# A change to a kernel

A Trainium2 kernel in raw Bass. Each change is traced through the code before it is run; then its result is given, and at the end why.

## The inputs

From the reference program:

~~~python
D_MODEL = 1024
BATCH = 1
SEQ = 512
DEPTH = 1
RET_HEADS = 4
RET_DK = 128
RET_DV = 256
RET_CHUNK = 128
DIFF_HEADS = 4
DIFF_DK = 128
DIFF_DV = 256
Q_BLOCK = 128
ROPE_THETA = 10000.0
N_GROUPS = 4
EXPERTS_PER_GROUP = 8
N_EXPERTS = 32
TOP_K = 2
D_EXPERT = 512
MOE_BLOCK = 128
EPS = 1e-6
RET_QK = 512
RET_V = 1024
DIFF_QK = 1024
DIFF_V = 1024
IN_OFFSETS = (512, 1024, 2048, 3072, 4096, 5120, 6144, 7168)
D_IN = 8192
CHUNK = 64
D_MIX = D_MODEL
ATTN_HEADS = 8
ATTN_KV_HEADS = 2
HEAD_DIM = 64
ATTN_GROUP = ATTN_HEADS // ATTN_KV_HEADS
WINDOW = 128
WIN_CHUNKS = WINDOW // CHUNK
BAND = (WIN_CHUNKS + 1) * CHUNK
D_ATTN = ATTN_HEADS * HEAD_DIM
D_KV = ATTN_KV_HEADS * HEAD_DIM
POOL_WINDOWS = (2, 4, 8, 16)
POOL_GROUPS = len(POOL_WINDOWS)
D_POOL = D_MIX - D_ATTN
POOL_GROUP_DIM = D_POOL // POOL_GROUPS
D_IN_2 = D_ATTN + 2 * D_KV + D_POOL
REL_BUCKETS = 32
REL_MAX_DIST = 128
PEER_KEYS = 128
PEER_EXPERTS = PEER_KEYS * PEER_KEYS
PEER_HEADS = 8
PEER_TOPK = 16
def setup_inputs(seed=0):
    out = dict(first_inputs(seed))
    for name, value in second_inputs(seed + 1).items():
        if name != "x":
            out[name + "_2"] = value
    return out
def setup_inputs(seed=0):
    import zlib
    import numpy as np
    out = dict(_drawn_inputs(seed))
    spreads = {}
    factors = {'lam_q1': 3.571,
     'lam_k1': 4.196,
     'lam_q2': 3.612,
     'lam_k2': 2.946,
     'diff_norm': 4.716,
     'b_router_group': 16.313,
     'b_router_expert': 4.253,
     'norm_final': 2.711,
     'norm1_g_2': 4.753,
     'q_norm_g_2': 8.0,
     'k_norm_g_2': 8.0,
     'attn_sinks_2': 8.0,
     'pool_scale_2': 14.675,
     'norm2_g_2': 64.0,
     'rel_bias_2': 4.399}
    for name, (base, spread) in spreads.items():
        noise = np.random.default_rng([zlib.crc32(name.encode()), seed]).standard_normal(out[name].shape)
        drawn = base * np.exp(spread * noise) if base else spread * noise
        out[name] = __import__('jax').numpy.asarray(drawn.astype(out[name].dtype))
    for name, factor in factors.items():
        out[name] = (out[name] * factor).astype(out[name].dtype)
    return out
~~~

## The kernel

This version passes the check below. Parts that the changes do not touch are left out, as marked.

~~~python
from contextlib import ExitStack
import concourse.bass as bass
from concourse import mybir
F32 = mybir.dt.float32
F32R = mybir.dt.float32r
I32 = mybir.dt.int32
U32 = mybir.dt.uint32
ACT = mybir.ActivationFunctionType
ALU = mybir.AluOpType
AX = mybir.AxisListType
P = 128
T = 512
TT = T // P
D = 1024
DC = D // P
# ... lines 16 to 20 left out
SLAB = 4096
# ... lines 22 to 41 left out
S_IN2 = S_MOE + 3 * EXPERTS
S_OUT2 = S_IN2 + 3
# ... lines 44 to 51 left out
        self.sem, self.n = sem, 0
# ... lines 53 to 85 left out
        src = m.weights[s] if isinstance(s, int) else m.weights[bass.ds(s, 1)].rearrange("a p n -> (a p) n")
# ... lines 87 to 96 left out
def act_high(m, act, s, j, slot):
    first_block = isinstance(s, int) and s < S_MOE
    if j % 2 == 0:
        act.wait_ge(m.half_loaded[j // 2], s * 16 + (16 if first_block else 16 * (S_MOE + 2 - S_IN2)))
    if first_block:
        if s >= 1:
            act.wait_ge(m.products, 4 * s + j - 3)
    elif j == 0 and (not isinstance(s, int) or s >= S_IN2 + 2):
        act.wait_ge(m.products, 4 * s - 4)
    w = SLAB // 4
    act.activation(m.high[:, slot, j * w:(j + 1) * w], m.half_slab[:, j // 2, (j % 2) * w:(j % 2 + 1) * w],
                   ACT.Copy).then_inc(m.highs, 1)
def pool_low(m, pool, s, slot, quarters=range(4)):
    w = SLAB // 4
    for j in quarters:
        pool.wait_ge(m.highs, split_number(s) + (j + 1))
        pool.tensor_tensor(m.low[:, slot, j * w:(j + 1) * w], m.half_slab[:, j // 2, (j % 2) * w:(j % 2 + 1) * w],
                           m.high[:, slot, j * w:(j + 1) * w].bitcast(F32), ALU.subtract).then_inc(m.lows, 1)
def split_ahead(m, nc, block, first, last, begun=False):
    @block.sync
    def _(sp):
        load_halves(m, sp, first + (1 if begun else 2), min(last + 3, S_MOE))
    @block.gpsimd
    def _(pool):
        if begun:
            pool_low(m, pool, first, 0, (1, 2, 3))
        for s in range(first + 1, min(last + 2, S_MOE)):
            pool_low(m, pool, s, 0)
# ... lines 125 to 150 left out
def split_acts(m, act, dve, source, high, low, counts, ahead=0):
# ... lines 152 to 157 left out
def stage_opening(nc, m, h):
    squares_sem, total, root, scaled = m.norm_sems
    n0 = m.norms
    m.norms += 1
    high, low = h
    with ExitStack() as own:
        sb = lambda name, shape, dt=F32: own.enter_context(nc.sbuf_tensor("op_" + name, shape, dt))
# ... lines 165 to 174 left out
        rstd = sb("rstd", [P, T])
# ... lines 176 to 178 left out
        work = sb("work", [P, DC, T])
        b_ada, raw = m.b_ada, m.raw
# ... lines 181 to 186 left out
        constants, angles, sines, c_acted, shift_mm, shift_ready, rounded = (
            m.sem(f"op_{v}") for v in ("constants", "angles", "sines", "c_acted", "shift_mm", "shift", "rounded"))
        block = own.enter_context(nc.Block(no_gpsimd_drain=True))
# ... lines 190 to 213 left out
        def _(pool):
            pool.wait_ge(rel_in, 32)
            pool.wait_ge(m.c_ready, 1)
            pool.tensor_copy(rel_wide[:, :, :], bcast(rel[:, :], 2, P)).then_inc(rel_widened, 1)
            pool_low(m, pool, 0, 0, (0,))
# ... lines 219 to 272 left out
        def _(dve):
# ... lines 274 to 314 left out
            for k in range(DC):
                dve.scalar_tensor_tensor(out=work[:, k, :], in0=m.xT[:, k, :], scalar=m.scale[:, 0, k:k + 1],
                                         in1=rstd[:, :], op0=ALU.mult, op1=ALU.mult).then_inc(scaled, 1)
# ... lines 318 to 322 left out
def modulate(m, dve, first, until, v, at):
    chain = lambda instruction: m.chain(dve, instruction)
# ... lines 325 to 411 stand in the diff
        straight = own.enter_context(nc.sbuf_tensor(name + "_straight", [P, T], F32))
        crossed = own.enter_context(nc.sbuf_tensor(name + "_crossed", [P, T], F32))
        block = own.enter_context(nc.Block(no_gpsimd_drain=True))
# ... lines 415 to 417 left out
        def _(pe):
            for s, _, _ in rotated:
                pe_features(m, pe, s, acts)
            for s, _ in values:
                pe_tokens(m, pe, s, acts)
        @block.vector
        def _(dve):
            chain = lambda instruction: m.chain(dve, instruction)
            for s, dst, chunk in rotated:
                for j in range(4):
                    m.wait_product(dve, s, j)
                    acc = m.bank[j]
                    dve.tensor_tensor(straight[:, :], acc[:, :], m.rot_cos[:, :], ALU.mult)
                    dve.tensor_tensor(crossed[0:half, :], acc[half:P, :], m.rot_sin[half:P, :], ALU.mult)
                    chain(dve.tensor_tensor(crossed[half:P, :], acc[0:half, :], m.rot_sin[0:half, :], ALU.mult))
                    chain(dve.tensor_tensor(dst[:, chunk + j, :], straight[:, :], crossed[:, :], ALU.add))
                    dve.sem_inc(m.emptied, 1)
        @block.scalar
        def _(act):
            if begun:
                for j in (2, 3):
                    act_high(m, act, rotated[0][0], j, 0)
            for s, _, _ in rotated:
                for j in range(4):
                    act_high(m, act, s + 1, j, 0)
            m.wait_emptied(act, 4 * len(rotated))
            for s, column in values:
                for j in range(4):
                    act_high(m, act, s + 1, j, 0)
                m.wait_product(act, s, 3)
                for j in range(TT):
                    act.activation(vals[:, j, column:column + 512], m.bank[j][:, :], ACT.Copy).then_inc(m.emptied, 1)
# ... lines 450 to 460 left out
def stage_retention(nc, m, qT, kT, vals, roT):
    with ExitStack() as own:
        sb = lambda name, shape: own.enter_context(nc.sbuf_tensor(name, shape, F32))
        decay = sb("decay", [P, HEADS, T])
        probs = sb("ret_probs", [P, 2, TT, T])
        squares = sb("ret_sq", [P, 2, T])
# ... lines 467 to 471 left out
        s.decay, s.scores, s.weighted, s.out_ready, s.squares, s.total, s.root, s.normed = (
            m.sem(f"ret_{x}") for x in ("decay", "scores", "weighted", "out", "squares", "total", "root", "normed"))
        block = own.enter_context(nc.Block(no_gpsimd_drain=True))
# ... lines 475 to 478 left out
        def _(sp):
            sp.dma_start(decay[:, :, :], m.dram.decay).then_inc(s.decay, 16)
            for i, a in enumerate(m.dram.lams):
                sp.dma_start(lam_in[:, i, :], a.to_broadcast([P, P])).then_inc(lam_loaded, 16)
# ... lines 483 to 509 left out
        def _(act):
            for h in range(HEADS):
                head_norm_act(m, act, o_banks[h % 2], ss_bank, squares, std, h, s)
            act.wait_ge(lam_ready, 1)
            act.activation(lam_e[:, :], lam_s[:, :], ACT.Exp).then_inc(lam_exp, 1)
# ... lines 515 to 548 left out
def stage_linear(nc, m, name, jobs, source=None, modulates=False):
    m.begin(jobs[0][0])
    gates = {"times_silu": ACT.Silu, "sigmoid": ACT.Sigmoid}
    with ExitStack() as own:
        gate = own.enter_context(nc.sbuf_tensor(name + "_gate", [P, 2, T], F32))
        gate_ready, gate_used, g0 = m.gate_ready, m.gate_used, m.gates
        final, f0 = m.tile_final, m.finals
        high_count, low_count = m.acts_high, m.acts_low
        block = own.enter_context(nc.Block(no_gpsimd_drain=True))
        tiles = [(job, j) for job in jobs for j in range(4)]
        h0 = m.act_splits
        first, last = jobs[0][0], jobs[-1][0]
# ... lines 561 to 566 left out
        def _(sp):
            def ada_half(t):
                if t >= 2:
                    sp.wait_ge(m.ada_used, t - 1)
                sp.dma_start(ada[:, t % 2, :], m.dram.w_ada[2 + t // 2][:, (t % 2) * 2 * D:(t % 2 + 1) * 2 * D]
                             ).then_inc(m.ada_loaded[1 + t % 2], 16)
            if modulates:
                sp.dma_start(c_act[:, :], m.dram.c.to_broadcast([P, D])).then_inc(m.ada_loaded[0], 16)
            for i, s in enumerate(range(first + 2, last + 3)):
                for t in range(4 * i, 4 * i + 4):
                    if modulates and t < MOD_TILES:
                        ada_half(t)
                if s < S_MOE:
                    load_halves(m, sp, s, s + 1)
        @block.gpsimd
        def _(pool):
            for s in range(first + 1, min(last + 2, S_MOE)):
                pool_low(m, pool, s, 0)
        @block.tensor
        def _(pe):
            for s, acts, needed, _, _, _ in jobs:
                if needed:
                    pe.wait_ge(low_count, h0 + needed)
                pe_features(m, pe, s, acts)
# ... lines 591 to 666 left out
        sb = lambda name, shape: own.enter_context(nc.sbuf_tensor(name, shape, F32))
# ... lines 668 to 670 left out
        squares = sb("diff_sq", [P, 2, T])
# ... lines 672 to 676 left out
        block = own.enter_context(nc.Block(no_gpsimd_drain=True))
# ... lines 678 to 805 left out
    squares, total, root, scaled = m.norm_sems
# ... lines 807 to 809 left out
        sb = lambda name, shape, dt=F32: own.enter_context(nc.sbuf_tensor("rt_" + name, shape, dt))
        rstd = sb("rstd", [P, T])
# ... lines 812 to 840 left out
        rows = sb("rows", [P, 2, D])
        loads, shifted, lg, gx_ready, gx_done, hot_ready, ranked, placed, table, turned, rows_ready, cleared, named = (
            m.sem(f"rt_{x}") for x in ("loads", "shifted", "lg", "gx_ready", "gx_done", "hot", "ranked", "placed", "table",
                                       "turned", "rows", "cleared", "named"))
        rows_out = [m.sem(f"rt_rows_out{i}") for i in range(2)]
        block = own.enter_context(nc.Block(no_gpsimd_drain=True))
# ... lines 847 to 850 left out
        def _(sp):
            sp.dma_start(w_r[:, :, :], d.w_router).then_inc(loads, 16)
            sp.dma_start(b_r[:, :], d.b_router.to_broadcast([P, 36])).then_inc(loads, 16)
            load_first_expert(m, sp)
            for t in range(TT):
                sp.wait_ge(rows_ready, 2 * (t + 1))
                sp.dma_start(d.h_rows[t * P:(t + 1) * P, :], rows[:, t % 2, :]).then_inc(rows_out[t % 2], 16)
# ... lines 858 to 1034 left out
def stage_experts(nc, m):
# ... lines 1036 to 1039 left out
    with ExitStack() as own:
        sb = lambda name, shape, dt=F32: own.enter_context(nc.sbuf_tensor("moe_" + name, shape, dt))
# ... lines 1042 to 1052 left out
        block = own.enter_context(nc.Block(no_gpsimd_drain=True))
# ... lines 1054 to 1073 left out
        def _(sp):
            for p in range(2, COUNT):
                for h in range(2):
                    if p >= 3:
                        sp.wait_ge(m.lows, slabs_before(p - 3) + 2 * h + 2)
                    sp.dma_start(raw(p, h), m.weights[slab_at[p]][:, h * half:(h + 1) * half]).then_inc(m.moe_loaded[p % 3][h], 16)
            e = sp.value_load(m.steer[0:1, 0:1], min_val=0, max_val=EXPERTS - 1)
            for i in range(2):
                sp.wait_ge(m.lows, slabs_before(COUNT + i - 3) + 4)
                sp.dma_start(m.over_w[i], m.weights[bass.ds(e * 3 + (S_MOE + i), 1)].rearrange("a p n -> (a p) n")
                             ).then_inc(m.over_gu[0], 16)
# ... lines 1085 to 1171 left out
        def _(act):
            def highs(p):
# ... lines 1174 to 1178 left out
            def turned(i):
# ... lines 1180 to 1218 left out
        def _(dve):
            def low(p, h):
                part = slice(h * half, (h + 1) * half)
# ... lines 1222 to 1224 left out
            def turned(i):
                for n in range(2):
                    part = slice(n * F, (n + 1) * F)
# ... lines 1228 to 1244 left out
            for i in range(E):
# ... lines 1246 to 1249 left out
                low(at_down(i), 0)
                hidden_low(i)
                low(at_down(i), 1)
                if i + 1 < E:
                    low(at_up(i + 1), 0)
# ... lines 1255 to 1305 stand in the diff
    units = [(t, half) for t in range(TT) for half in range(2)]
# ... lines 1307 to 1315 stand in the diff
        q_std, less_sinks = sb("q_std", [P, TT * H]), sb("less_sinks", [P, H])
        sq = sb("sq", [P, 4, T])
        d_pool = sq
        run, tail = sb("run", [P, 2, T]), sb("tail", [P, 16])
# ... lines 1320 to 1356 stand in the diff
        @block.gpsimd
        def _(pool):
            for x in range(TILES):
                pool.wait_ge(highs, x + 1)
                if x >= SLOTS_AHEAD:
                    pool.wait_ge(done, x - SLOTS_AHEAD + 1)
                pool.tensor_tensor(low[:, x % SLOTS_AHEAD, :], raw[:, x % RING, :], high[:, x % SLOTS_AHEAD, :].bitcast(F32),
                                   ALU.subtract).then_inc(lows, 1)
        @block.tensor
        def _(pe):
            def part(x, bank, ks, first, last):
# ... lines 1368 to 1394 left out
            def output(u):
                t, half = units[u]
                first = first_key(t) // P
# ... lines 1398 to 1415 left out
            def fill(u):
                if u < 4:
# ... lines 1418 to 1421 left out
                    part(POOL_TILE + u, m.bank[7], range(DC), 0, DC - 1).then_inc(done, 1)
                elif u < 6:
                    pooling(2 * (u - 4))
                else:
                    pe.wait_ge(pooled_low, 4)
# ... lines 1427 to 1436 stand in the diff
                for j in range(4):
                    mm = part(j, m.bank[j], (k,), 0, DC - 1)
                    if k == DC - 1:
                        mm.then_inc(done, 1)
            part(K_TILE, m.bank[6], range(DC), 0, DC - 1).then_inc(done, 1)
            part(V_TILE, m.bank[7], range(DC), 0, DC - 1).then_inc(done, 1)
# ... lines 1443 to 1448 stand in the diff
                                   start=True, stop=True)
            mm.then_inc(q_sums, 1)
            pe.wait_ge(v_turned, 1)
            for t in range(TT):
                mm = pe.transpose(m.bank[7][:, t * P:(t + 1) * P], vT[:, t * P:(t + 1) * P], m.ident)
# ... lines 1454 to 1475 left out
        def _(act):
# ... lines 1477 to 1489 left out
            def outs_high(u):
# ... lines 1491 to 1493 left out
                act.activation(x_high[r:r + HD, 0:4, t * P:(t + 1) * P],
                               m.bank[6][r:r + HD, :].rearrange("p (h q) -> p h q", q=P), ACT.Copy).then_inc(out_high, 1)
            def pooling_high(g):
# ... lines 1497 to 1508 stand in the diff
            for x in range(4, 8):
                split(x)
            for j in range(4):
                act.wait_ge(done, j + 1)
                act.activation(sq[:, j, :], m.bank[j][:, :], ACT.Square).then_inc(q_squares, 1)
            act.wait_ge(done, K_TILE + 1)
            act.activation(k_sq[:, :], m.bank[6][:, :], ACT.Square).then_inc(k_squared, 1)
# ... lines 1516 to 1526 left out
            for u, (t, half) in enumerate(units):
# ... lines 1528 to 1534 left out
                first = first_key(t) // P
# ... lines 1536 to 1554 left out
        def _(dve):
# ... lines 1556 to 1559 left out
            def shift(u):
# ... lines 1561 to 1595 left out
            def average(g):
                window = 2 << g
                dve.wait_ge(pool_sb, g + 1)
                src, step, a = poolT[:, g, :], 1, 0
                while step < window:
                    dve.tensor_copy(run[:, a, 0:step], src[:, 0:step])
                    chain(dve.tensor_tensor(run[:, a, step:T], src[:, step:T], src[:, 0:T - step], ALU.add))
                    src = run[:, a, :]
# ... lines 1604 to 1606 left out
                chain(dve.scalar_tensor_tensor(out=d_pool[:, g, :], in0=src, scalar=1.0 / window, in1=poolT[:, g, :],
                                               op0=ALU.mult, op1=ALU.subtract))
                chain(dve.tensor_tensor(d_pool[:, g, 0:16], tail[:, :], poolT[:, g, 0:16], ALU.subtract))
                dve.sem_inc(averaged, 1)
            def pooling_low(g):
# ... lines 1612 to 1626 stand in the diff
            dve.wait_ge(loads, 16 * (H + 1))
            chain(dve.tensor_tensor(bias[:, :, :], bias[:, :, :],
                                    bcast(m.const[:, C_MASK:C_MASK + BAND], 1, H), ALU.add))
            for j in range(4):
                dve.wait_ge(q_squares, j + 1)
                dve.tensor_copy(qT[:, j, :], m.bank[j][:, :]).then_inc(q_copied, 1)
            dve.wait_ge(k_root, 1)
# ... lines 1634 to 1659 left out
def stage_peer(nc, m, h, xT):
    H, K, N = PH, TOPK, PK
    RING, ROWS_AHEAD = 4, 5
# ... lines 1663 to 1675 left out
    squares, total, root, scaled = m.norm_sems
# ... lines 1677 to 1682 left out
    def adds_by(v):
# ... lines 1684 to 1690 stand in the diff
            pb = lambda name, shape, dt=F32: part.enter_context(nc.sbuf_tensor("pe_" + name, shape, dt))
            work, rstd = pb("work", [P, DC, T]), pb("rstd", [P, T])
        with ExitStack() as part:
            pb = lambda name, shape, dt=F32: part.enter_context(nc.sbuf_tensor("pe_" + name, shape, dt))
            sc = pb("sc", [P, TT, 2 * H, N])
        with ExitStack() as part:
            pb = lambda name, shape, dt=F32: part.enter_context(nc.sbuf_tensor("pe_" + name, shape, dt))
# ... lines 1698 to 1700 left out
        with ExitStack() as part:
            pb = lambda name, shape, dt=F32: part.enter_context(nc.sbuf_tensor("pe_" + name, shape, dt))
            cand, cand2 = pb("cand", [P, H, K * K]), pb("cand2", [P, H, K * K])
        with ExitStack() as part:
            pb = lambda name, shape, dt=F32: part.enter_context(nc.sbuf_tensor("pe_" + name, shape, dt))
            coef_high0, coef_low0 = pb("coef_high", [P, 4, DENSE], F32R), pb("coef_low", [P, 4, DENSE], F32R)
        hot = sb("hot", [P, 2, 2, HOT, N])
        with ExitStack() as part:
            pb = lambda name, shape, dt=F32: part.enter_context(nc.sbuf_tensor("pe_" + name, shape, dt))
            subkeys, q = pb("subkeys", [P, 2 * H, N]), pb("q", [P, 2, T])
        rows = sb("rows", [P, ROWS_AHEAD, D])
        with ExitStack() as part:
            pb = lambda name, shape, dt=F32: part.enter_context(nc.sbuf_tensor("pe_" + name, shape, dt))
            sums = pb("sums", [P, 2, D])
# ... lines 1715 to 1729 left out
        raw_in = [m.sem(f"pe_raw{i}") for i in range(RING)]
# ... lines 1731 to 1741 left out
        block = own.enter_context(nc.Block(no_gpsimd_drain=True))
# ... lines 1743 to 1750 left out
        def _(sp):
            for g in range(CHUNKS):
                if g >= RING:
                    wait_low(sp, g - RING)
                if g < V0:
                    src = m.weights[S_WQ + g // 4][:, (g % 4) * D:(g % 4 + 1) * D]
                else:
                    first = 4 * v_slab((g - V0) // 4) + g % 4
                    src = d.v_rows[first * P:(first + 1) * P, :]
# ... lines 1760 to 2159 left out
def stage_overflow(nc, m):
    F = 512
    with ExitStack() as own:
        sb = lambda name, shape, dt=F32: own.enter_context(nc.sbuf_tensor("ov_" + name, shape, dt))
        xT = sb("xT", [P, D])
# ... lines 2165 to 2172 left out
        xt_mm, xt_sb, gu, gated, hid_ready, hidt_mm, hidt_sb, y_mm, y_sb, y_out = (
            m.sem(f"ov_{v}") for v in ("xt_mm", "xt_sb", "gu", "gated", "hid", "hidt_mm", "hidt_sb", "y_mm", "y_sb", "y_out"))
        block = own.enter_context(nc.Block(no_gpsimd_drain=True))
        d = m.dram
        def each(engine, body):
            number = engine.value_load(m.steer[0:1, OVER:OVER + 1], min_val=0, max_val=OVER)
            for b in range(OVER):
                with engine.If(number > b):
# ... lines 2181 to 2186 stand in the diff
                    if b == 0 and i < 2:
                        continue
                    if b >= 2 and i < 2:
                        sp.wait_ge(gu, 2 * (b - 2) + i + 1)
                    elif b >= 2:
                        sp.wait_ge(y_mm, b - 1)
                    sp.dma_start(w[b % 2][i], m.weights[bass.ds(e * 3 + (S_MOE + i), 1)].rearrange("a p n -> (a p) n")
                                 ).then_inc((gu_in if i < 2 else down_in)[b % 2], 16)
            each(sp, body)
# ... lines 2196 to 2247 left out
        def _(act):
            def turned(b):
# ... lines 2250 to 2264 left out
        def _(dve):
            def body(b):
                dve.wait_ge(gated, b + 1)
                dve.wait_ge(gu, 2 * b + 2)
                if b >= 1:
                    dve.wait_ge(hidt_mm, b)
                dve.tensor_tensor(hid[:, :], gate[:, :], m.bank[1][:, :], ALU.mult).then_inc(hid_ready, 1)
                dve.wait_ge(y_mm, b + 1)
                if b >= 1:
                    dve.wait_ge(y_out, 16 * b)
                for half in range(2):
                    dve.tensor_copy(y[:, half * F:(half + 1) * F], m.bank[2 + half][:, :]).then_inc(y_sb, 1)
            each(dve, body)
def program(nc, d):
    with ExitStack() as ctx:
        m = Names()
        m.dram = d
        m.weights = d.weights
        held = lambda name: ctx.enter_context(nc.semaphore(name))
        m.sem = lambda name: nc.alloc_semaphore(name=name)
        keep = lambda name, shape, dt=F32: ctx.enter_context(nc.sbuf_tensor(name, shape, dt))
        m.psum = ctx.enter_context(nc.psum_tensor("psum", [P, 8, 512], F32))
        m.bank = [m.psum[:, i, :] for i in range(8)]
        m.tile_final, m.finals = held("tile_final"), 0
        m.acts_high, m.acts_low, m.act_splits = held("acts_high"), held("acts_low"), 0
        m.half_loaded = [held(f"half_loaded{i}") for i in range(4)]
        m.highs, m.lows = held("slab_highs"), held("slab_lows")
        m.products = held("products")
        m.chain = Chain(held("vector_order"))
        m.emptied, m.emptied_after = held("banks_emptied"), 0
        m.gate_ready, m.gate_used, m.gates = held("gate_ready"), held("gate_used"), 0
        m.norm_sems, m.norms = [held(f"norm_{x}") for x in ("squares", "total", "root", "scaled")], 0
        m.const = keep("const", [P, C_END])
        m.ident = m.const[:, C_IDENT:C_IDENT + P]
        m.ones = m.const[:, C_ONES:C_ONES + P]
        m.halves = m.const[:, C_HALVES:C_HALVES + P]
        m.causal = m.const[:, C_CAUSAL:C_CAUSAL + P]
        m.before = m.const[:, C_BEFORE:C_BEFORE + P]
        m.vec = keep("vec", [P, 5, DC])
# ... lines 2304 to 2306 left out
        m.mod = keep("mod", [P, 48])
        m.b_ada, m.raw = keep("b_ada", [P, 48]), keep("mod_raw", [P, 48])
        m.ada_loaded, m.ada_used, m.c_ready = [held(f"ada_loaded{i}") for i in range(3)], held("ada_used"), held("c_ready")
        m.scale = keep("scale", [P, 2, DC])
        m.eps = keep("eps", [P, 1])
# ... lines 2312 to 2314 left out
        m.pair_w = keep("pair_w", [P, 2, TT])
        m.steer = keep("steer", [P, 8], I32)
        m.xT = keep("xT", [P, DC, T])
        xT = m.xT
        before_stages = nc.snapshot_sems()
        with ExitStack() as first:
# ... lines 2321 to 2349 left out
            with ExitStack() as parts:
                do = [parts.enter_context(nc.sbuf_tensor(name, [P, DC, T], F32R)) for name in ("do_high", "do_low")]
                other = parts.enter_context(nc.sbuf_tensor("diff_gate", [P, DC, T], F32))
                stage_linear(nc, m, "mix_out", [
                    (S_GD, h, 0, "sigmoid", (other, 0), None), (S_GD + 1, h, 0, "sigmoid", (other, 4), None),
                    (S_DO, do, DC, "add_times", (merged, 0, other), h),
# ... lines 2356 to 2367 stand in the diff
        m.spare_slab = hT[:, :, :].rearrange("p c t -> p (c t)")
        m.over_w = [m.half_slab[:, 2 * i:2 * i + 2, :].rearrange("p a n -> p (a n)") for i in range(2)]
        m.moe_loaded = [[m.sem(f"moe_loaded{i}_{h}") for h in range(2)] for i in range(3)]
        m.over_gu, m.over_x_in = [[m.sem(f"over_{x}{i}") for i in range(2)] for x in ("gu", "x")]
# ... lines 2372 to 2384 stand in the diff
    import concourse.bacc as bacc
    from concourse.bass_utils import run_bass_kernel_spmd
# ... lines 2387 to 2414 left out
    weights = np.stack(slabs)
# ... lines 2416 to 2479 left out
    d.y_rows = scratch("y_rows", (2 * T, D))
# ... lines 2481 to 2488 left out
~~~

## The check

Each version is built for the chip and then run in the instruction-level simulator with its race detector on. The run must end, and the outputs must be finite and agree with the reference within bounds. A version can fail by a data race, a semaphore race, a deadlock, NaN or inf, wrong values, a read of memory that it has not written, or a refusal by the build. The simulator fills memory that was never written with NaN and refuses most reads of bytes that still belong to an earlier tile.

## Change 1, to the kernel above

~~~diff
--- before.py
+++ after.py
@@ -325,87 +325,6 @@
     chain(dve.tensor_tensor(m.mod[:, first:until], m.raw[:, first:until], m.b_ada[:, first:until], ALU.add))
     chain(dve.tensor_scalar(m.raw[:, 0:8], m.mod[:, at:at + 8], 1.0, None, ALU.add))
     chain(dve.tensor_tensor(m.scale[:, v, :], m.raw[:, 0:8], m.vec[:, v, :], ALU.mult))
-def stage_norm(nc, m, name, src, dst, scale, work=None):
-    work = dst if work is None else work
-    squares, total, root, scaled = m.norm_sems
-    n = m.norms
-    m.norms += 1
-    with ExitStack() as own:
-        rstd = own.enter_context(nc.sbuf_tensor(name + "_rstd", [P, T], F32))
-        block = own.enter_context(nc.Block(no_gpsimd_drain=True))
-        @block.scalar
-        def _(act):
-            for k in range(DC):
-                act.activation(work[:, k, :], src[:, k, :], ACT.Square).then_inc(squares, 1)
-            act.wait_ge(total, n + 1)
-            act.activation(rstd[:, :], m.bank[4][:, :], ACT.Sqrt, bias=m.eps[:, :], scale=1.0 / D).then_inc(root, 1)
-        @block.tensor
-        def _(pe):
-            for k in range(DC):
-                pe.wait_ge(squares, n * DC + k + 1)
-                mm = pe.matmul(m.bank[4][:, :], m.ones, work[:, k, :], start=(k == 0), stop=(k == DC - 1))
-            mm.then_inc(total, 1)
-        @block.vector
-        def _(dve):
-            dve.wait_ge(root, n + 1)
-            m.chain(dve, dve.reciprocal(rstd[:, :], rstd[:, :]))
-            for k in range(DC):
-                dve.scalar_tensor_tensor(out=dst[:, k, :], in0=src[:, k, :], scalar=scale[:, k:k + 1],
-                                         in1=rstd[:, :], op0=ALU.mult, op1=ALU.mult).then_inc(scaled, 1)
-def stage_norm_split(nc, m, name, src, dst, scale, shift=None, first=None):
-    squares, total, root, scaled = m.norm_sems
-    n = m.norms
-    m.norms += 1
-    high, low = dst
-    with ExitStack() as own:
-        rstd = own.enter_context(nc.sbuf_tensor(name + "_rstd", [P, T], F32))
-        work = own.enter_context(nc.sbuf_tensor(name + "_work", [P, DC, T], F32))
-        rounded = m.sem(name + "_rounded")
-        block = own.enter_context(nc.Block(no_gpsimd_drain=True))
-        @block.sync
-        def _(sp):
-            if first is not None:
-                load_halves(m, sp, first, first + 2)
-        @block.gpsimd
-        def _(pool):
-            if first is not None:
-                pool_low(m, pool, first, 0)
-        @block.scalar
-        def _(act):
-            for k in range(DC):
-                act.activation(work[:, k, :], src[:, k, :], ACT.Square).then_inc(squares, 1)
-            if first is not None:
-                for j in range(4):
-                    act_high(m, act, first, j, 0)
-            act.wait_ge(total, n + 1)
-            act.activation(rstd[:, :], m.bank[4][:, :], ACT.Sqrt, bias=m.eps[:, :], scale=1.0 / D).then_inc(root, 1)
-            for k in range(DC):
-                act.wait_ge(scaled, n * DC + k + 1)
-                if shift is None:
-                    rounding = act.activation(high[:, k, :], work[:, k, :], ACT.Copy)
-                else:
-                    rounding = act.activation(high[:, k, :], work[:, k, :], ACT.Identity, bias=shift[:, k:k + 1])
-                rounding.then_inc(rounded, 1)
-        @block.tensor
-        def _(pe):
-            for k in range(DC):
-                pe.wait_ge(squares, n * DC + k + 1)
-                mm = pe.matmul(m.bank[4][:, :], m.ones, work[:, k, :], start=(k == 0), stop=(k == DC - 1))
-            mm.then_inc(total, 1)
-        @block.vector
-        def _(dve):
-            dve.wait_ge(root, n + 1)
-            m.chain(dve, dve.reciprocal(rstd[:, :], rstd[:, :]))
-            for k in range(DC):
-                dve.scalar_tensor_tensor(out=work[:, k, :], in0=src[:, k, :], scalar=scale[:, k:k + 1],
-                                         in1=rstd[:, :], op0=ALU.mult, op1=ALU.mult).then_inc(scaled, 1)
-            for k in range(DC):
-                dve.wait_ge(rounded, k + 1)
-                if shift is None:
-                    dve.tensor_tensor(low[:, k, :], work[:, k, :], high[:, k, :].bitcast(F32), ALU.subtract)
-                else:
-                    dve.scalar_tensor_tensor(out=low[:, k, :], in0=work[:, k, :], scalar=shift[:, k:k + 1],
-                                             in1=high[:, k, :].bitcast(F32), op0=ALU.add, op1=ALU.subtract)
 def stage_project(nc, m, name, rotated, values, acts, vals, begun=False):
     m.begin(rotated[0][0])
     with ExitStack() as own:
@@ -1255,51 +1174,17 @@
                     low(at_up(i + 1), 1)
                 if i + 2 < E:
                     turned(i + 2)
-def stage_combine(nc, m, xT):
-    with ExitStack() as own:
-        rows = own.enter_context(nc.sbuf_tensor("cmb_rows", [P, 2, 2, D], F32))
-        arrived = [m.sem(f"cmb_in{i}") for i in range(2)]
-        mixed, turned, added = (m.sem(f"cmb_{v}") for v in ("mixed", "turned", "added"))
-        block = own.enter_context(nc.Block(no_gpsimd_drain=True))
-        @block.sync
-        def _(sp):
-            for t in range(TT):
-                if t >= 2:
-                    sp.wait_ge(turned, 2 * (t - 1))
-                for k in range(2):
-                    first = k * T + t * P
-                    sp.dma_start(rows[:, t % 2, k, :], m.dram.y_rows[first:first + P, :]).then_inc(arrived[t % 2], 16)
-        @block.vector
-        def _(dve):
-            chain = lambda instruction: m.chain(dve, instruction)
-            def mix(t):
-                dve.wait_ge(arrived[t % 2], 32 * (t // 2 + 1))
-                y0, y1 = rows[:, t % 2, 0, :], rows[:, t % 2, 1, :]
-                chain(dve.tensor_scalar(y0, y0, m.pair_w[:, 0, t:t + 1], None, ALU.mult))
-                dve.scalar_tensor_tensor(out=y0, in0=y1, scalar=m.pair_w[:, 1, t:t + 1], in1=y0,
-                                         op0=ALU.mult, op1=ALU.add).then_inc(mixed, 1)
-            mix(0)
-            for t in range(TT):
-                if t + 1 < TT:
-                    mix(t + 1)
-                for k in range(DC):
-                    dve.wait_ge(turned, 2 * t + k // 4 + 1)
-                    out = xT[:, k, t * P:(t + 1) * P]
-                    dve.scalar_tensor_tensor(out=out, in0=m.bank[2 * (t % 2) + k // 4][:, (k % 4) * P:(k % 4 + 1) * P],
-                                             scalar=m.mod[:, 40 + k:41 + k], in1=out, op0=ALU.mult,
-                                             op1=ALU.add).then_inc(added, 1)
-        @block.tensor
-        def _(pe):
-            for t in range(TT):
-                pe.wait_ge(mixed, t + 1)
-                if t >= 2:
-                    pe.wait_ge(added, DC * (t - 1))
-                for k in range(DC):
-                    mm = pe.transpose(m.bank[2 * (t % 2) + k // 4][:, (k % 4) * P:(k % 4 + 1) * P],
-                                      rows[:, t % 2, 0, k * P:(k + 1) * P], m.ident)
-                    if k % 4 == 3:
-                        mm.then_inc(turned, 1)
-def stage_attend(nc, m, h, gain):
+def attend_source(m, x):
+    if x < 4:
+        s, j = S_IN2, x
+    elif x < 6:
+        s, j = S_IN2 + 2, x - 4
+    elif x < 10:
+        s, j = S_IN2 + 1, x - 6
+    else:
+        s, j = S_OUT2 + (x - 10) // 4, (x - 10) % 4
+    return m.weights[s][:, j * D:(j + 1) * D]
+def stage_attend(nc, m, h, final_gain, gain):
     x_high, x_low = h
     H, RING, SLOTS_AHEAD = SWA_HEADS, 4, 8
     K_TILE, V_TILE, POOL_TILE, OUT_TILE, TILES = 4, 5, 6, 10, 18
@@ -1307,9 +1192,9 @@
     EARLY = 4
     with ExitStack() as own:
         sb = lambda name, shape, dt=F32: own.enter_context(nc.sbuf_tensor("at_" + name, shape, dt))
-        raw = sb("raw", [P, RING, D])
+        raw, raw_in = m.ring, m.ring_in
         high, low = sb("high", [P, SLOTS_AHEAD, D], F32R), sb("low", [P, SLOTS_AHEAD, D], F32R)
-        work, rstd = sb("work", [P, DC, T]), sb("rstd", [P, T])
+        work = sb("work", [P, DC, T])
         qT, poolT = work[:, 0:4, :], work[:, 4:8, :]
         kT, vT, vals = sb("k", [P, T]), sb("v_turned", [P, T]), sb("v", [P, TT, P])
         k_sq, k_std, k_gain = sb("k_sq", [P, T]), sb("k_std", [P, T]), sb("k_gain", [P, 1])
@@ -1320,37 +1205,39 @@
         bias, sc, pT = sb("bias", [P, H, BAND]), sb("sc", [P, H, BAND]), sb("pT", [P, 2 * H, P])
         less_max, es, den = (sb(v, [P, 2, H // 2]) for v in ("less_max", "es", "den"))
         pool_w = sb("pool_w", [P, 4, P])
+        rows = [part[:, :, :].rearrange("p a b -> p (a b)").rearrange("p (y d) -> p y d", d=D) for part in (sc, pT, sq, bias)]
+        share = run[:, :, :].rearrange("p a (t n) -> p a t n", n=P)
+        ones_and_square, both_gains = sb("ones_and_square", [P, DC, 2]), sb("both_gains", [P, DC])
+        sums, roots, scaled_sum = sb("sums", [P, TT, 2]), sb("roots", [P, TT, 2]), sb("scaled_sum", [P, TT])
+        spread_of = sb("spread_of", [P, 2, 2, P])
         first_outs = sb("first_outs", [P, 4, EARLY // 2 * P])
-        raw_in = [m.sem(f"at_raw{i}") for i in range(RING)]
-        (highs, lows, done, squares, total, root, scaled, rounded, x_lows, q_squares, k_squared, q_sums, k_sums, q_root, k_root,
+        (highs, lows, done, squares, scaled, rounded, x_lows, q_squares, k_squared, q_sums, k_sums, q_root, k_root,
          q_copied, k_ready, v_turned, v_mm, vals_ready, loads, scores, scored, shifted, exped, probs, turned, turned_sb, out_mm,
          out_high, out_sb, pool_sb, averaged, pooled, pooled_high, pooled_low, first_high, first_low) = (
             m.sem(f"at_{x}") for x in (
-                "highs", "lows", "done", "squares", "total", "root", "scaled", "rounded", "x_lows", "q_squares", "k_squared",
+                "highs", "lows", "done", "squares", "scaled", "rounded", "x_lows", "q_squares", "k_squared",
                 "q_sums", "k_sums", "q_root", "k_root", "q_copied", "k_ready", "v_turned", "v_mm", "vals_ready", "loads", "scores",
                 "scored", "shifted", "exped", "probs", "turned", "turned_sb", "out_mm", "out_high", "out_sb", "pool_sb",
                 "averaged", "pooled", "pooled_high", "pooled_low", "first_high", "first_low"))
+        rows_in = [m.sem(f"at_rows{i}") for i in range(TT)]
+        (shares, mixed, added, summed, sums_sb, first_root, first_scaled, second_root, spread_ready, spread, final) = (
+            m.sem(f"at_{x}") for x in ("shares", "mixed", "added", "summed", "sums_sb", "first_root", "first_scaled", "second_root",
+                                       "spread_ready", "spread", "final"))
         block = own.enter_context(nc.Block(no_gpsimd_drain=True))
         d = m.dram
-        def source(x):
-            if x < K_TILE:
-                s, j = S_IN2, x
-            elif x < POOL_TILE:
-                s, j = S_IN2 + 2, x - K_TILE
-            elif x < OUT_TILE:
-                s, j = S_IN2 + 1, x - POOL_TILE
-            else:
-                s, j = S_OUT2 + (x - OUT_TILE) // 4, (x - OUT_TILE) % 4
-            return m.weights[s][:, j * D:(j + 1) * D]
         def first_key(t):
             return P if t == 0 else 0
         @block.sync
         def _(sp):
-            for x in range(TILES):
-                if x >= RING:
-                    sp.wait_ge(lows, x - RING + 1)
-                sp.dma_start(raw[:, x % RING, :], source(x)).then_inc(raw_in[x % RING], 16)
-                if x == RING - 1:
+            for t in range(TT):
+                for i in range(2):
+                    first = i * T + t * P
+                    sp.dma_start(rows[t][:, i, :], d.y_rows[first:first + P, :]).then_inc(rows_in[t], 16)
+            for x in range(RING, TILES):
+                sp.wait_ge(lows, x - RING + 1)
+                sp.dma_start(raw[:, x % RING, :], attend_source(m, x)).then_inc(raw_in[x % RING], 16)
+                if x == 2 * RING - 1:
+                    sp.wait_ge(mixed, 2 * TT)
                     for i in range(H):
                         sp.dma_start(bias[:, i, :], d.bias_band[i]).then_inc(loads, 16)
                     sp.dma_start(pool_w[:, :, :], d.pool_w).then_inc(loads, 16)
@@ -1427,10 +1314,42 @@
                     pe.wait_ge(scored, u + 1)
                     for j in (2 * (u - 6), 2 * (u - 6) + 1):
                         part(OUT_TILE + j, m.bank[j], range(4, DC), 4, None)
-            for k in range(DC):
-                pe.wait_ge(squares, k + 1)
-                mm = pe.matmul(m.bank[4][:, :], m.ones, work[:, k, :], start=(k == 0), stop=(k == DC - 1))
-            mm.then_inc(total, 1)
+            def mix(t):
+                pe.wait_ge(rows_in[t], 32)
+                if t >= 2:
+                    pe.wait_ge(added, DC * (t - 1))
+                for k in range(DC):
+                    out = m.bank[2 * (t % 2) + k // 4][:, (k % 4) * P:(k % 4 + 1) * P]
+                    pe.matmul(out, rows[t][:, 0, k * P:(k + 1) * P], share[:, 0, t, :], start=True, stop=False)
+                    mm = pe.matmul(out, rows[t][:, 1, k * P:(k + 1) * P], share[:, 1, t, :], start=False, stop=True)
+                    if k % 4 == 3:
+                        mm.then_inc(mixed, 1)
+            def sum_squares(t):
+                pe.wait_ge(squares, 2 * t + 2)
+                if t >= 2:
+                    pe.wait_ge(sums_sb, t - 1)
+                for k in range(DC):
+                    mm = pe.matmul(m.bank[4 + 2 * (t % 2)][:, 0:2], work[:, k, t * P:(t + 1) * P], ones_and_square[:, k, :],
+                                   start=(k == 0), stop=(k == DC - 1))
+                mm.then_inc(summed, 1)
+            def spread_roots(t):
+                pe.wait_ge(spread_ready, t + 1)
+                pe.matmul(m.bank[5][:, t * P:(t + 1) * P], m.ones, spread_of[:, t % 2, 0, :], start=True, stop=True)
+                pe.matmul(m.bank[7][:, t * P:(t + 1) * P], m.ones, spread_of[:, t % 2, 1, :], start=True, stop=True
+                          ).then_inc(spread, 1)
+            pe.wait_ge(shares, 1)
+            mix(0)
+            mix(1)
+            sum_squares(0)
+            mix(2)
+            sum_squares(1)
+            mix(3)
+            spread_roots(0)
+            sum_squares(2)
+            spread_roots(1)
+            sum_squares(3)
+            spread_roots(2)
+            spread_roots(3)
             pe.wait_ge(lows, 4)
             for k in range(DC):
                 pe.wait_ge(x_lows, k + 1)
@@ -1443,6 +1362,7 @@
             pe.wait_ge(k_squared, 1)
             pe.matmul(m.bank[4][:, :], m.halves, k_sq[:, :], start=True, stop=True).then_inc(k_sums, 1)
             pe.wait_ge(q_squares, 4)
+            pe.wait_ge(final, 1)
             for t in range(TT):
                 for c in range(4):
                     mm = pe.matmul(m.bank[5][:, t * H + c:t * H + c + 5:4], sq[:, c, t * P:(t + 1) * P], m.halves[:, 0:P:HD],
@@ -1497,12 +1417,32 @@
                 act.wait_ge(pooled, g + 1)
                 act.activation(x_high[:, 4 + g, :], m.bank[7][:, :], ACT.Identity, scale=m.small[:, 2 + g:3 + g]
                                ).then_inc(pooled_high, 1)
-            for k in range(DC):
-                act.activation(work[:, k, :], m.xT[:, k, :], ACT.Square).then_inc(squares, 1)
+            def square(t):
+                tok = slice(t * P, (t + 1) * P)
+                for i in range(2):
+                    act.wait_ge(added, DC * t + 4 * i + 4)
+                    act.activation(work[:, 4 * i:4 * i + 4, tok], m.xT[:, 4 * i:4 * i + 4, tok], ACT.Square).then_inc(squares, 1)
+            def root_one(t):
+                act.wait_ge(sums_sb, t + 1)
+                act.activation(roots[:, t, 0:1], sums[:, t, 0:1], ACT.Sqrt, bias=m.eps[:, :], scale=1.0 / D).then_inc(first_root, 1)
+            def root_two(t):
+                act.wait_ge(first_scaled, t + 1)
+                act.activation(roots[:, t, 1:2], scaled_sum[:, t:t + 1], ACT.Sqrt, bias=m.eps[:, :], scale=1.0 / D
+                               ).then_inc(second_root, 1)
             for x in range(4):
                 split(x)
-            act.wait_ge(total, 1)
-            act.activation(rstd[:, :], m.bank[4][:, :], ACT.Sqrt, bias=m.eps[:, :], scale=1.0 / D).then_inc(root, 1)
+            square(0)
+            square(1)
+            root_one(0)
+            square(2)
+            root_two(0)
+            root_one(1)
+            square(3)
+            root_two(1)
+            root_one(2)
+            root_two(2)
+            root_one(3)
+            root_two(3)
             for k in range(DC):
                 act.wait_ge(scaled, k + 1)
                 act.activation(x_high[:, k, :], work[:, k, :], ACT.Copy).then_inc(rounded, 1)
@@ -1612,15 +1552,65 @@
                 dve.wait_ge(pooled_high, g + 1)
                 dve.scalar_tensor_tensor(out=x_low[:, 4 + g, :], in0=m.bank[7][:, :], scalar=m.small[:, 2 + g:3 + g],
                                          in1=x_high[:, 4 + g, :].bitcast(F32), op0=ALU.mult, op1=ALU.subtract).then_inc(pooled_low, 1)
-            dve.wait_ge(root, 1)
-            chain(dve.reciprocal(rstd[:, :], rstd[:, :]))
+            def add(t):
+                for k in range(DC):
+                    if k % 4 == 0:
+                        dve.wait_ge(mixed, 2 * t + k // 4 + 1)
+                    out = m.xT[:, k, t * P:(t + 1) * P]
+                    dve.scalar_tensor_tensor(out=out, in0=m.bank[2 * (t % 2) + k // 4][:, (k % 4) * P:(k % 4 + 1) * P],
+                                             scalar=m.mod[:, 40 + k:41 + k], in1=out, op0=ALU.mult,
+                                             op1=ALU.add).then_inc(added, 1)
+            def take_sums(t):
+                dve.wait_ge(summed, t + 1)
+                dve.tensor_copy(sums[:, t, :], m.bank[4 + 2 * (t % 2)][:, 0:2]).then_inc(sums_sb, 1)
+            def scale_sum(t):
+                dve.wait_ge(first_root, t + 1)
+                chain(dve.reciprocal(roots[:, t, 0:1], roots[:, t, 0:1]))
+                dve.tensor_scalar(scaled_sum[:, t:t + 1], sums[:, t, 1:2], roots[:, t, 0:1], roots[:, t, 0:1],
+                                  ALU.mult, ALU.mult).then_inc(first_scaled, 1)
+            def make_spread(t):
+                dve.wait_ge(second_root, t + 1)
+                chain(dve.reciprocal(roots[:, t, 1:2], roots[:, t, 1:2]))
+                if t >= 2:
+                    dve.wait_ge(spread, t - 1)
+                dve.tensor_scalar(spread_of[:, t % 2, 0, :], m.ident, roots[:, t, 0:1], None, ALU.mult)
+                dve.tensor_scalar(spread_of[:, t % 2, 1, :], m.ident, roots[:, t, 0:1], roots[:, t, 1:2],
+                                  ALU.mult, ALU.mult).then_inc(spread_ready, 1)
+            for i in range(2):
+                for t in range(TT):
+                    last = dve.tensor_scalar(share[:, i, t, :], m.ident, m.pair_w[:, i, t:t + 1], None, ALU.mult)
+            last.then_inc(shares, 1)
+            chain(dve.memset(ones_and_square[:, :, :], 1.0))
+            dve.tensor_tensor(ones_and_square[:, :, 1], final_gain, final_gain, ALU.mult)
+            chain(dve.tensor_tensor(both_gains[:, :], final_gain, gain, ALU.mult))
+            add(0)
+            add(1)
+            take_sums(0)
+            scale_sum(0)
+            add(2)
+            make_spread(0)
+            take_sums(1)
+            scale_sum(1)
+            add(3)
+            make_spread(1)
+            take_sums(2)
+            scale_sum(2)
+            make_spread(2)
+            take_sums(3)
+            scale_sum(3)
+            make_spread(3)
+            dve.wait_ge(spread, TT)
             for k in range(DC):
-                dve.scalar_tensor_tensor(out=work[:, k, :], in0=m.xT[:, k, :], scalar=gain[:, k:k + 1],
-                                         in1=rstd[:, :], op0=ALU.mult, op1=ALU.mult).then_inc(scaled, 1)
+                dve.scalar_tensor_tensor(out=work[:, k, :], in0=m.xT[:, k, :], scalar=both_gains[:, k:k + 1],
+                                         in1=m.bank[7][:, :], op0=ALU.mult, op1=ALU.mult).then_inc(scaled, 1)
                 if k >= 2:
                     rest(k - 2)
             rest(DC - 2)
             rest(DC - 1)
+            for k in range(DC):
+                last = dve.scalar_tensor_tensor(out=m.xT[:, k, :], in0=m.xT[:, k, :], scalar=final_gain[:, k:k + 1],
+                                                in1=m.bank[5][:, :], op0=ALU.mult, op1=ALU.mult)
+            last.then_inc(final, 1)
             dve.scalar_tensor_tensor(out=k_gain[:, :], in0=m.small[:, 0:1], scalar=float(HD) ** -0.5, in1=m.small[:, 1:2],
                                      op0=ALU.mult, op1=ALU.mult)
             chain(dve.tensor_scalar(less_sinks[:, :], m.sinks[:, :], -1.0, None, ALU.mult))
@@ -1684,7 +1674,7 @@
         return min(N, max(0, (v + 1 - ADD_AT) * 6 // 5))
     with ExitStack() as own:
         sb = lambda name, shape, dt=F32: own.enter_context(nc.sbuf_tensor("pe_" + name, shape, dt))
-        raw = sb("raw", [P, RING, D])
+        raw = m.ring
         high = sb("high", [P, RING, D], F32R)
         low = sb("low", [P, RING, D], F32R)
         with ExitStack() as part:
@@ -2181,6 +2171,8 @@
                     body(b)
         @block.sync
         def _(sp):
+            for x in range(4):
+                sp.dma_start(m.ring[:, x, :], attend_source(m, x)).then_inc(m.ring_in[x], 16)
             def body(b):
                 e = sp.value_load(m.steer[0:1, b:b + 1], min_val=0, max_val=EXPERTS - 1)
                 for i in range(3):
@@ -2356,12 +2348,14 @@
                     (S_DO + 1, do, DC, "add_times", (merged, 4, other), h),
                     (S_OUT, h, 2 * DC, "add_scaled", (xT, 0, m.mod[:, 16:24]), None),
                     (S_OUT + 1, h, 2 * DC, "add_scaled", (xT, 4, m.mod[:, 16:24]), None)], source=(roT, do[0], do[1]))
+        m.ring = keep("ring", [P, 4, D])
+        m.ring_in = [held(f"ring{i}") for i in range(4)]
         block_one = ctx.enter_context(ExitStack())
         m.half_slab = block_one.enter_context(nc.sbuf_tensor("half_slab_moe", [P, 4, SLAB // 2], F32))
-        m.high, m.low = (block_one.enter_context(nc.sbuf_tensor(name, [P, 2, SLAB], F32R)) for name in ("slab_high_moe", "slab_low_moe"))
         hT = block_one.enter_context(nc.sbuf_tensor("hT", [P, DC, T], F32))
         m.over_x = block_one.enter_context(nc.sbuf_tensor("over_x", [P, 2, D], F32))
         tokens_of = block_one.enter_context(ExitStack())
+        m.high, m.low = (tokens_of.enter_context(nc.sbuf_tensor(name, [P, 2, SLAB], F32R)) for name in ("slab_high_moe", "slab_low_moe"))
         m.moe_x = tokens_of.enter_context(nc.sbuf_tensor("moe_x", [P, 2, D], F32))
         m.moe_x_in = [m.sem(f"moe_x{i}") for i in range(2)]
         stage_route(nc, m, xT, hT, m.scale[:, 1, :], m.mod[:, 24:32])
@@ -2372,13 +2366,11 @@
         stage_experts(nc, m)
         tokens_of.close()
         stage_overflow(nc, m)
-        stage_combine(nc, m, xT)
-        stage_norm(nc, m, "norm_final", xT, xT, m.vec[:, 2, :], work=hT)
         block_one.close()
         nc.clear_and_free_semaphores(nc.allocated_since(before_stages))
         nc.all_engine_barrier()
         h = [keep("h_high", [P, DC, T], F32R), keep("h_low", [P, DC, T], F32R)]
-        stage_attend(nc, m, h, m.vec[:, 3, :])
+        stage_attend(nc, m, h, m.vec[:, 2, :], m.vec[:, 3, :])
         stage_peer(nc, m, h, xT)
 def kernel(**inputs):
     import numpy as np
~~~

### Trace

1. Inventory, in diff order.
- `stage_norm` and `stage_norm_split` are removed.
- `stage_combine` is removed and `attend_source(m, x)` is added. `stage_attend` gains `final_gain`.
- In `stage_attend`, `raw, raw_in` become `m.ring, m.ring_in`, and `rstd` goes. `rows` are views of `sc, pT, sq, bias`, and `share` is a view of `run`. New small tiles and eleven new semaphores plus `rows_in` appear.
- SP loads y rows first, then tiles 4 to 17. The bias load waits on `mixed`.
- PE gets `mix` (banks 0-3), `sum_squares` (banks 4 and 6), `spread_roots` (banks 5 and 7) and a wait on `final`.
- ACT gets `square`, `root_one` and `root_two`. DVE gets the adds, sums, spreads and a rewrite of `m.xT`.
- `stage_peer` uses `raw = m.ring`.
- `stage_overflow` SP starts four DMAs into `m.ring` on `m.ring_in`.
- `program` makes `m.ring` and `m.ring_in`, moves `m.high`/`m.low` into `tokens_of`, and drops the two stage calls.

2. Do the row views divide? `pT` holds 16*128 = 2048 fp32 and `sq` 4*512 = 2048, so each gives two rows of 1024. `sc` and `bias` are 8*BAND. The kernel's BAND constant is left out; keys spanning two blocks, as in `first_key`, suggest 256, which gives 2048. The reference's 192 is a different layout's constant.

3. Is the mixing product right? `share[:, i, t, :]` is ident times `pair_w[:, i, t]`. With `rows[t]` as the stationary [token, feature] operand, the output is [feature, token], weighted by token. Each k opens with start=True and immediately accumulates once. A later k in that bank clears bits, not data, so closed columns survive.

4. Banks 0-3: mix(0) uses 0 and 1, and mix(1) uses 2 and 3. mix(2) waits `added` >= 8, so add(0) has left banks 0 and 1. mix(3) waits 16. The first projection into banks 0-3 follows `x_lows`, which DVE gives after add(3).

5. Do the interleaved queues deadlock? PE runs mix0, mix1, sum0. DVE runs add0, add1, then take0, which needs sum0, and that needs `squares` >= 2 from add0. ACT square(1) needs `added` 16, then root_one(0) needs `sums_sb` 1. DVE scale0 then add2 needs mix2, which follows sum0. ACT square(2) needs 24, then root_two(0). DVE make_spread(0) gets `second_root` 1.
Middle: take1 needs sum1 (`squares` 4). scale1 then add3 needs mix3 (`added` 16). ACT square(3) reaches 32. sum2 needs `squares` 6 and `sums_sb` 1.
Last: make_spread(3) needs `spread` >= 2, given by spread_roots(1), which precedes sum3 on PE. spread_roots(3) takes `spread` to 4. No cycle appears.

6. Banks 4-7: sum2 overwrites bank 4 after `sums_sb` 1, and sum3 overwrites bank 6 after 2. DVE reads 5 and 7 only after `spread` 4. Bank 7 is rewritten by V_TILE after `x_lows` 8, later than all scaling reads. Could q_sums overwrite bank 5 while `m.xT` is scaled from it? `pe.wait_ge(final, 1)` closes that. Banks 4 and 6 have had their last copies by then.

7. Same-engine reads on DVE: `sums` goes through `sums_sb`, ACT and `first_root` before scale_sum reads it. Both reciprocals and the memset are chained. `ones_and_square` column 1 is covered by the next chained instruction on a strict FIFO engine. `work` squares are overwritten only after `spread` 4, which follows every sum_squares on PE.

8. Arithmetic: the first root is 1/sqrt(sum x²/D + eps). Scaled sum is sum(x²g²) times its square, which is the second norm's sum. Bank 7 carries r1*r2 and bank 5 carries r1, so `work` and `m.xT` match the two norms in sequence.

9. View reuse: `bias` is reloaded after `mixed` 8. `sq` is rewritten after `done`, behind all mixes in PE's program order. `run` is next written once `pool_sb` has arrived, also later. SP stops at x = 7 for `mixed`, which needs only the y rows and shares, so the ring cannot block it.

10. Space: attend gains 64+32+32+32+16+2048 and loses 2048 for `rstd`, a net of 176 B before padding, while raw 16 KiB moves to the ring. In the expert stages the ring adds 16 KiB; those stages' own lists are left out, so no total forms. Overflow loses the 64 KiB of high and low. Its definition of `w` is left out, so whether it used them is not shown.

11. The ring across the stage boundary. Overflow SP issues `dma_start(m.ring[:, x, :], ...).then_inc(m.ring_in[x], 16)` for x = 0 to 3. The printed overflow code has no wait on `ring_in`. The data buffer is kept to the end. Are the semaphores? `before_stages = nc.snapshot_sems()` runs before the first stages, while `m.ring_in = [held(f"ring{i}") ...]` runs after them. Then comes `nc.clear_and_free_semaphores(nc.allocated_since(before_stages))`. Taken at its words, that set includes ring0 to ring3, since `held` differs only in when its context exits.

12. Following that: DMA increments of 16 may still be arriving when the clear executes. The Trainium skill's page on DMA states that only the full completion count shows that a transfer landed, and nothing waits for it before the clear. The later barrier aligns engines but does not wait for those DMAs. If the increments came first, they are erased and ACT's wait for the first tile finds 0. If they come late, they strike a freed number that a new `at_` semaphore may hold. The old loads created `at_raw` after the clear and issued there, so this exposure is new. The interior of `allocated_since` is not shown; if it excludes scoped semaphores, this suspicion vanishes.

13. Peer reuses `m.ring` with its own `pe_raw` semaphores, after attend's last ring reads and the stage boundary. Removing the old norm drops its `m.norms` increment together with its semaphore increments, which is consistent.

14. Weighing: the attend dataflow closes on all printed lines. The fault standing is the clear of `ring0` to `ring3` while their DMAs are unwaited. An unordered clear comes before the hang that lost counts would cause. The forecast is a semaphore race, with real doubt over whether scoped semaphores belong to the cleared set.

Verdict before the run: it fails with a semaphore race (chance of passing: 42 in 100).

### Result

The version deadlocked.

~~~text
DeadlockException: Deadlock detected!
simulate(): machine quiescent with 69 timeline(s) still parked — deadlock:
  core 0 I-11589: parked on SemWait { wait: SyncWait { sync_type: semaphore, id: 124, ant_name: Some("at_lows"), wait_mode: sem_ge_imm, wait_value: Some(1), wait_reg: None }, receive_overhead_ns: 0 }
  core 0 I-11629: parked on SemWait { wait: SyncWait { sync_type: semaphore, id: 123, ant_name: Some("at_highs"), wait_mode: sem_ge_imm, wait_value: Some(1), wait_reg: None }, receive_overhead_ns: 35 }
  core 0 I-11712: parked on SemWait { wait: SyncWait { sync_type: semaphore, id: 126, ant_name: Some("at_squares"), wait_mode: sem_ge_imm, wait_value: Some(2), wait_reg: None }, receive_overhead_ns: 29 }
[cut]
~~~

## Trying a fix

Steps 11 and 12 found it. `at_highs` at 1 and `at_lows` at 1 stay unmet because ACT's first split likely waits on a cleared `ring0`; `at_squares` at 2 waits behind it. The message is cut. `m.ring_in` must predate the snapshot, outside the cleared set.

~~~diff
--- before.py
+++ after.py
@@ -2309,4 +2309,5 @@
         m.xT = keep("xT", [P, DC, T])
         xT = m.xT
+        m.ring_in = [held(f"ring{i}") for i in range(4)]
         before_stages = nc.snapshot_sems()
         with ExitStack() as first:
@@ -2350,5 +2351,4 @@
                     (S_OUT + 1, h, 2 * DC, "add_scaled", (xT, 4, m.mod[:, 16:24]), None)], source=(roT, do[0], do[1]))
         m.ring = keep("ring", [P, 4, D])
-        m.ring_in = [held(f"ring{i}") for i in range(4)]
         block_one = ctx.enter_context(ExitStack())
         m.half_slab = block_one.enter_context(nc.sbuf_tensor("half_slab_moe", [P, 4, SLAB // 2], F32))
~~~

Allocated before the snapshot, the four semaphores keep their 16 counts through the clear, so ACT's first four splits can start even if a load lands late. SBUF is unchanged. Four semaphore numbers stay taken in attend and peer; `at_highs` was 123, which leaves room below 256 for the printed names. The attend stage has not yet run past its first splits, so a hidden race or value fault is the main doubt. Chance of passing: 80 in 100.

The patched version passed the check.

The pass confirms that allocating `m.ring_in` before the snapshot ends the deadlock; the patched version was not run on a chip. This cures the fault: the four counts survive the clear, and the early loads stay. It gives up four semaphore numbers, held for longer. That ACT's first split waits on `ring0` is a guess at the left-out body of `split`. The body of `allocated_since` is not printed either; that its set held ring0 to ring3 is inferred from the two runs, which differ only in where `m.ring_in` is allocated.

## Why change 1 failed

A semaphore whose increments are to be counted across `clear_and_free_semaphores` must lie outside the set that it clears, and here allocating it before `snapshot_sems()` does that; the rule comes from the code's own snapshot and clear, and the runs bear it out. Before the change, loads, counts and waits all lay after the clear. A chip would be harmed too: a clear after the increments leaves the wait unmet, and one before them sends DMA increments to freed semaphores (not run).

The trace in hindsight. Steps 11 and 12 reached the cause. Step 14 chose the wrong ending: "An unordered clear comes before the hang" assumed that the checker would report the clear. The loads start at the head of the overflow stage's SP queue, well ahead of the clear, so the loss of landed counts was the outcome that needed no late arrival, and the 0 left behind is a certain hang. Why no race was reported is not shown.

Step 5 found no cycle, but it began ACT at `square` and skipped `for x in range(4): split(x)`, which stands before `square(0)`. Step 9 rightly places a wait for `mixed` at x = 7, but it is false that `mixed` "needs only the y rows and shares, so the ring cannot block it". On PE `mix(2)` stands behind `sum_squares(0)`, which needs ACT's `square(0)`, and that follows the four splits of the preloaded ring tiles. SP also waits earlier, at x = 4 for `lows` 1, which depends on those same tiles. The patched version keeps these waits and passes, since the ring counts are there to start the splits.

To carry over. When a load is moved ahead of a bulk semaphore clear and its wait stays behind it, check that its semaphore is outside the cleared set, as one allocated before the snapshot is here. If it is not, follow the erased count to the first wait on it, since landed increments that are lost give a hang.
